# Whole-row vector operations for the gathered expert rows, in place of two half-row operations

A Trainium2 kernel in raw Bass, reviewed for correctness before it was run.

## The reference

~~~python
import math
import jax, jax.numpy as jnp
from jax import lax
import numpy as np
D_MODEL = 2048
BATCH = 1
SEQ = 512
DEPTH = 1
CHUNK = 64
N_PREV_CHUNKS = 8
BAND = N_PREV_CHUNKS + 1
REL_CLIP = 128
A_HEADS = 8
A_HEAD_DIM = 128
A_WIDTH = A_HEADS * A_HEAD_DIM
LRU_WIDTH = 512
LRU_BLOCKS = 8
LRU_BLOCK_DIM = LRU_WIDTH // LRU_BLOCKS
CONV_WIDTH = 4
LRU_C = 8.0
N_MEM = 256
C_HEADS = 4
C_HEAD_DIM = 128
C_WIDTH = C_HEADS * C_HEAD_DIM
MIX_WIDTH = A_WIDTH + LRU_WIDTH + C_WIDTH
IN_WIDTH = 3 * A_WIDTH + 2 * LRU_WIDTH + C_WIDTH
N_BRANCHES = 3
PEER_HEADS = 8
N_KEYS = 128
N_EXPERTS = N_KEYS * N_KEYS
PEER_QDIM = 256
PEER_HALF = PEER_QDIM // 2
PEER_TOPK = 16
TOK_BLOCK = 128
EPS = 1e-6
NEG = -1e30
kernel_name = "hybrid_chunk_attn_rglru_memxattn_peer"
def rms_norm(x, g):
    xf = x.astype(jnp.float32)
    y = xf * lax.rsqrt(jnp.mean(xf * xf, axis=-1, keepdims=True) + EPS)
    return (y * g.astype(jnp.float32)).astype(x.dtype)
def chunk_band_attention(q, k, v, rel_bias):
    B, S, H, Dh = q.shape
    nC = S // CHUNK
    qc = q.reshape(B, nC, CHUNK, H, Dh)
    pad = ((0, 0), (N_PREV_CHUNKS, 0), (0, 0), (0, 0), (0, 0))
    kp = jnp.pad(k.reshape(B, nC, CHUNK, H, Dh), pad)
    vp = jnp.pad(v.reshape(B, nC, CHUNK, H, Dh), pad)
    kb = jnp.concatenate([kp[:, j:j + nC] for j in range(BAND)], axis=2)
    vb = jnp.concatenate([vp[:, j:j + nC] for j in range(BAND)], axis=2)
    s = jnp.einsum('bnqhd,bnkhd->bnhqk', qc, kb).astype(jnp.float32) * (Dh ** -0.5)
    qi = np.arange(CHUNK)[:, None]
    km = np.arange(BAND * CHUNK)[None, :]
    dist = N_PREV_CHUNKS * CHUNK + qi - km
    ridx = np.clip(dist, -REL_CLIP, REL_CLIP) + REL_CLIP
    bias = rel_bias[:, ridx].astype(jnp.float32)
    valid = (np.arange(nC)[:, None] + km // CHUNK) >= N_PREV_CHUNKS
    s = jnp.where(valid[None, :, None, None, :], s + bias[None, None], NEG)
    p = jax.nn.softmax(s, axis=-1).astype(v.dtype)
    o = jnp.einsum('bnhqk,bnkhd->bnqhd', p, vb)
    return o.reshape(B, S, H * Dh)
def rg_lru_branch(xl, gl, conv_w, conv_b, wa, ba, wx, bx, lam):
    B, S, W = xl.shape
    xc = lax.conv_general_dilated(
        xl, conv_w.astype(xl.dtype)[:, None, :], window_strides=(1,),
        padding=[(CONV_WIDTH - 1, 0)], dimension_numbers=('NWC', 'WIO', 'NWC'),
        feature_group_count=W) + conv_b
    xg = xc.reshape(B, S, LRU_BLOCKS, LRU_BLOCK_DIM)
    r = jax.nn.sigmoid(jnp.einsum('bsgi,gij->bsgj', xg, wa).reshape(B, S, W) + ba).astype(jnp.float32)
    i = jax.nn.sigmoid(jnp.einsum('bsgi,gij->bsgj', xg, wx).reshape(B, S, W) + bx).astype(jnp.float32)
    log_a = -LRU_C * r * jax.nn.softplus(-lam.astype(jnp.float32))
    a = jnp.exp(log_a)
    mult = jnp.sqrt(jnp.clip(1.0 - jnp.exp(2.0 * log_a), 1e-12, 1.0))
    u = mult * (i * xc.astype(jnp.float32))
    def combine(l, r_):
        a1, b1 = l
        a2, b2 = r_
        return a1 * a2, a2 * b1 + b2
    _, h = lax.associative_scan(combine, (a, u), axis=1)
    return (h * jax.nn.gelu(gl.astype(jnp.float32))).astype(xl.dtype)
def memory_cross_attention(qc, mem, mem_norm_g, w_mem_kv, xq_g, xk_g):
    B, S, _ = qc.shape
    mn = rms_norm(mem, mem_norm_g)
    kv = mn @ w_mem_kv
    k, v = jnp.split(kv, 2, axis=-1)
    q = rms_norm(qc.reshape(B, S, C_HEADS, C_HEAD_DIM), xq_g)
    k = rms_norm(k.reshape(B, N_MEM, C_HEADS, C_HEAD_DIM), xk_g)
    v = v.reshape(B, N_MEM, C_HEADS, C_HEAD_DIM)
    s = jnp.einsum('bshd,bmhd->bhsm', q, k).astype(jnp.float32) * (C_HEAD_DIM ** -0.5)
    p = jax.nn.softmax(s, axis=-1).astype(v.dtype)
    return jnp.einsum('bhsm,bmhd->bshd', p, v).reshape(B, S, C_WIDTH)
def peer(h, w_peer_q, peer_keys, peer_u, peer_v):
    B, S, D = h.shape
    q = (h @ w_peer_q).reshape(B, S, PEER_HEADS, 2, PEER_HALF)
    s = jnp.einsum('bshcd,hckd->bshck', q, peer_keys).astype(jnp.float32)
    sv, si = lax.top_k(s, PEER_TOPK)
    cand = (sv[..., 0, :, None] + sv[..., 1, None, :]).reshape(B, S, PEER_HEADS, PEER_TOPK * PEER_TOPK)
    cidx = (si[..., 0, :, None] * N_KEYS + si[..., 1, None, :]).reshape(B, S, PEER_HEADS, PEER_TOPK * PEER_TOPK)
    fv, fpos = lax.top_k(cand, PEER_TOPK)
    idx = jnp.take_along_axis(cidx, fpos, axis=-1)
    g = jax.nn.softmax(fv, axis=-1).astype(h.dtype)
    nb = (B * S) // TOK_BLOCK
    xb = h.reshape(nb, TOK_BLOCK, D)
    ib = idx.reshape(nb, TOK_BLOCK, PEER_HEADS, PEER_TOPK)
    gb = g.reshape(nb, TOK_BLOCK, PEER_HEADS, PEER_TOPK)
    def block(args):
        xt, it, gt = args
        u = peer_u[it]
        act = jax.nn.gelu(jnp.einsum('thkd,td->thk', u, xt)) * gt
        return jnp.einsum('thk,thkd->td', act, peer_v[it])
    out = lax.map(block, (xb, ib, gb))
    return out.reshape(B, S, D)
def setup_inputs(seed: int = 0) -> dict:
    key = jax.random.key(seed)
    ks = jax.random.split(key, 32)
    f32 = jnp.float32
    D = D_MODEL
    nrm = lambda k, shape, scale: jax.random.normal(k, shape, f32) * scale
    gain = lambda k, shape: 1.0 + 0.02 * jax.random.normal(k, shape, f32)
    a_init = jax.random.uniform(ks[10], (LRU_WIDTH,), f32, 0.9, 0.999) ** (1.0 / LRU_C)
    lru_lambda = jnp.log(a_init) - jnp.log1p(-a_init)
    w_branch = jnp.concatenate([
        nrm(ks[17], (A_WIDTH, D), A_WIDTH ** -0.5),
        nrm(ks[18], (LRU_WIDTH, D), LRU_WIDTH ** -0.5),
        nrm(ks[19], (C_WIDTH, D), C_WIDTH ** -0.5)], axis=0)
    return {
        "x": nrm(ks[0], (BATCH, SEQ, D), 1.0),
        "mem": nrm(ks[1], (BATCH, N_MEM, D), 1.0),
        "norm1_g": gain(ks[2], (D,)),
        "w_in": nrm(ks[3], (D, IN_WIDTH), D ** -0.5),
        "attn_q_norm_g": gain(ks[4], (A_HEAD_DIM,)),
        "attn_k_norm_g": gain(ks[5], (A_HEAD_DIM,)),
        "rel_bias": nrm(ks[6], (A_HEADS, 2 * REL_CLIP + 1), 0.1),
        "conv_w": nrm(ks[7], (CONV_WIDTH, LRU_WIDTH), CONV_WIDTH ** -0.5),
        "conv_b": nrm(ks[8], (LRU_WIDTH,), 0.02),
        "lru_wa": nrm(ks[9], (LRU_BLOCKS, LRU_BLOCK_DIM, LRU_BLOCK_DIM), LRU_BLOCK_DIM ** -0.5),
        "lru_ba": nrm(ks[11], (LRU_WIDTH,), 0.02),
        "lru_wx": nrm(ks[12], (LRU_BLOCKS, LRU_BLOCK_DIM, LRU_BLOCK_DIM), LRU_BLOCK_DIM ** -0.5),
        "lru_bx": nrm(ks[13], (LRU_WIDTH,), 0.02),
        "lru_lambda": lru_lambda,
        "mem_norm_g": gain(ks[14], (D,)),
        "w_mem_kv": nrm(ks[15], (D, 2 * C_WIDTH), D ** -0.5),
        "xq_norm_g": gain(ks[16], (C_HEAD_DIM,)),
        "xk_norm_g": gain(ks[20], (C_HEAD_DIM,)),
        "w_gate": nrm(ks[21], (D, N_BRANCHES * D), D ** -0.5),
        "b_gate": nrm(ks[22], (N_BRANCHES * D,), 0.02),
        "w_branch": w_branch,
        "w_o": nrm(ks[23], (D, D), D ** -0.5),
        "norm2_g": gain(ks[24], (D,)),
        "w_peer_q": nrm(ks[25], (D, PEER_HEADS * PEER_QDIM), D ** -0.5),
        "peer_keys": nrm(ks[26], (PEER_HEADS, 2, N_KEYS, PEER_HALF), PEER_HALF ** -0.5),
        "peer_u": nrm(ks[27], (N_EXPERTS, D), D ** -0.5),
        "peer_v": nrm(ks[28], (N_EXPERTS, D), 0.5),
    }
def reference(x, mem, norm1_g, w_in, attn_q_norm_g, attn_k_norm_g, rel_bias, conv_w, conv_b,
              lru_wa, lru_ba, lru_wx, lru_bx, lru_lambda, mem_norm_g, w_mem_kv, xq_norm_g, xk_norm_g,
              w_gate, b_gate, w_branch, w_o, norm2_g, w_peer_q, peer_keys, peer_u, peer_v):
    B, S, D = x.shape
    for _ in range(DEPTH):
        h = rms_norm(x, norm1_g)
        proj = h @ w_in
        cuts = np.cumsum([A_WIDTH, A_WIDTH, A_WIDTH, LRU_WIDTH, LRU_WIDTH])
        qa, ka, va, xl, gl, qc = jnp.split(proj, cuts, axis=-1)
        qa = rms_norm(qa.reshape(B, S, A_HEADS, A_HEAD_DIM), attn_q_norm_g)
        ka = rms_norm(ka.reshape(B, S, A_HEADS, A_HEAD_DIM), attn_k_norm_g)
        va = va.reshape(B, S, A_HEADS, A_HEAD_DIM)
        o_a = chunk_band_attention(qa, ka, va, rel_bias)
        o_b = rg_lru_branch(xl, gl, conv_w, conv_b, lru_wa, lru_ba, lru_wx, lru_bx, lru_lambda)
        o_c = memory_cross_attention(qc, mem, mem_norm_g, w_mem_kv, xq_norm_g, xk_norm_g)
        y_a = o_a @ w_branch[:A_WIDTH]
        y_b = o_b @ w_branch[A_WIDTH:A_WIDTH + LRU_WIDTH]
        y_c = o_c @ w_branch[A_WIDTH + LRU_WIDTH:]
        g = jax.nn.sigmoid(h @ w_gate + b_gate).reshape(B, S, N_BRANCHES, D)
        merged = g[:, :, 0] * y_a + g[:, :, 1] * y_b + g[:, :, 2] * y_c
        x = x + merged @ w_o
        x = x + peer(rms_norm(x, norm2_g), w_peer_q, peer_keys, peer_u, peer_v)
    return x
_drawn_inputs = setup_inputs
def setup_inputs(seed=0):
    import zlib
    import numpy as np
    out = dict(_drawn_inputs(seed))
    spreads = {}
    factors = {'attn_q_norm_g': 16.2,
     'attn_k_norm_g': 5.679,
     'rel_bias': 17.588,
     'lru_ba': 56.608,
     'lru_bx': 45.128,
     'mem_norm_g': 5.487,
     'xq_norm_g': 6.82,
     'xk_norm_g': 6.632,
     'b_gate': 5.145,
     'conv_b': 4.222,
     'norm2_g': 4.608}
    for name, (base, spread) in spreads.items():
        noise = np.random.default_rng([zlib.crc32(name.encode()), seed]).standard_normal(out[name].shape)
        drawn = base * np.exp(spread * noise) if base else spread * noise
        out[name] = __import__('jax').numpy.asarray(drawn.astype(out[name].dtype))
    for name, factor in factors.items():
        out[name] = (out[name] * factor).astype(out[name].dtype)
    return out
~~~

## The kernel before

This version passed the check below.

Parts that the change does not touch are left out, as marked.

~~~python
from contextlib import ExitStack
import concourse.bass as bass
import numpy as np
from concourse import mybir
F32 = mybir.dt.float32
U32 = mybir.dt.uint32
F32R = mybir.dt.float32r
ALU = mybir.AluOpType
ACT = mybir.ActivationFunctionType
AX_X = mybir.AxisListType.X
P = 128
D = 2048
KC = D // P
S = 512
TT = S // P
MEM = 256
MT = MEM // P
CHUNK = 64
HA = 8
HC = 4
DH = 128
LC = 4
TAPS = 4
CLIP = 128
NREL = 2 * CLIP + 1
EXT = 3 * P
PH = 8
NKEYS = 128
TOPK = 16
JG = 8
NG = NKEYS // JG
NX = 64
NS = P // NX
TM = S - P
ND = TM - NX
TG = TT - 1
TB = 32
NTB = ND // TB
HT = TB // 4
TAB_PARTS = 8 * NTB
PAIRS = PH * TOPK
EPS = 1e-6
NEG = -1e30
LOWEST = -3.0e38
SCALE = float(DH) ** -0.5
SLOTS = 4
T_MK = 0
T_MV = T_MK + HC
T_LRU = T_MV + 4
T_QK = T_LRU + LC
N_QK = 2 * HA
T_V = T_QK + N_QK
T_QC = T_V + 8
T_MIX = T_QC + HC + LC
T_WO = T_MIX + 4 * KC
T_PQ = T_WO + KC
S_QK = T_QK - T_LRU
S_V = T_V - T_LRU
S_QC = T_QC - T_LRU
S_MIX = T_MIX - T_LRU
S_WO = T_WO - T_LRU
LAG = 4
R_U1 = 3 * PH
R_TAB = R_U1 + JG
R_V = R_TAB + 2 * JG
R_DVE = R_TAB + 1
X_AFTER, EXP_AFTER, ROUTE_AFTER = 5, 5, 6
BANK_U = (2, 3)
HALF_USED = 3 * (T_PQ - T_LRU)
ROWS_U = PAIRS + NX
W_PIECES, G_PIECES = 5, 4
FIRST_ROWS = (1, 1, 1, 1, 1, 1, 1)
G_TURN, T_LAST, N_TURN = 3, 13, 3
U_ROWS = (20, 20, 20)
V_ROWS = (20, 20, 20, 20, 20, 20, 20, 20)
TAIL_NONE = ((4,), (4,), (4,), ())
A_MIX, A_WO, A_PQ = 64, 16, 16
A_ALL = A_MIX + A_WO + A_PQ
A_GATES = A_MIX - 4
A_N = 4
RINGS = 16 * (T_LRU // SLOTS)
QUIET = 12
MIX_TILES = 4 * KC
B_ROWS = tuple(0 if m < QUIET or m in (63, 64) else (1, 2, 2)[m % 3] if m < MIX_TILES else (1, 1, 2, 1)[m % 4]
# ... lines 85 to 87 left out
N_B = sum(B_ROWS)
N_EARLY = N_B + sum(U1_ROWS)
assert N_EARLY % 4 == 0
R_TAIL = R_V + 2 * JG * (NG - LAG)
R_END = R_TAIL + JG * LAG
E_R = 2 * PH
NH = HA + HC
ORDER = (0, 2, 1, 3)
FILLS = 4 * (HC + LC)
# ... lines 97 to 107 left out
FILL_BEFORE, FILL_BEHIND = fills()
# ... lines 109 to 127 left out
def hybrid_block(nc, x_t, mem_t, g1, g2, gmem, head_g, w_memk, w_memv, w_qk, w_lru_in, w_v, rel_rev,
                 lru_w, lru_vec, w_mix, b_gate, w_o, w_pq, keys, w_exp, u_rows, v_rows, out_t):
    ctx = ExitStack()
    with ctx:
        def sb(name, shape, dt=F32):
            return ctx.enter_context(nc.sbuf_tensor(name, shape, dt))
        def sem(name):
            return ctx.enter_context(nc.semaphore(name))
# ... lines 136 to 148 left out
        rinv = sb("rinv", [P, 2, TT])
        QM, KV, QC, GL, XL = 0, 4096, 12288, 14336, 16384
        MK, MV, TZ, Z = 18448, 19472, 20496, 22544
        base = -(-nc.sbuf_base // 64) * 64
        def place(name, kib, dims, dt=F32):
            return nc.alloc_sbuf_tensor_at(name, [P, *dims], dt, offset=base + int(kib * 1024))
        xT = place("xT", 0, [KC, S])
        hT = place("hT", 32, [KC, S])
        ring = [place(f"ring{i}", 64 + 8 * i, [16, P]) for i in range(SLOTS)]
        arena = place("arena", 96, [Z + 4096])
        p_hi = place("p_hi", 80, [16, P], F32R)
        p_lo = place("p_lo", 88, [16, P], F32R)
        norm_hi = place("norm_hi", 0, [KC, S], F32R)
        norm_lo = place("norm_lo", 32, [KC, S], F32R)
        rext = place("rext", 180.0625, [EXT])[0:HA, :]
        mix_hi_b = place("mix_hi_b", 160, [KC, TM], F32R)
        mix_hi_a = place("mix_hi_a", 190.5, [KC, P], F32R)
        mix_lo = [place("mix_lo_a", 96, [HA, S], F32R), place("mix_lo_b", 152, [LC, S], F32R),
                  place("mix_lo_c", 144, [HC, S], F32R)]
        w_hi = [place(f"w_hi{i}", 80 + 16 * i, [16, P], F32R) for i in range(2)]
        w_lo = [place(f"w_lo{i}", 88 + 16 * i, [16, P], F32R) for i in range(2)]
        h_hi = place("h_hi", 32, [KC, S], F32R)
        h_lo = place("h_lo", 112, [KC, TM], F32R)
        h_tok = place("h_tok", 32, [KC, S])[:, :, TM:]
        x_tok = place("x_tok", 180.5, [KC, P])
        g_acc = place("g_acc", 32, [KC, S])[:, :, TM:]
        x_acc2 = place("x_acc2", 180.5, [KC, P])
        ohA = [place("ohA", 0, [KC, S])[:, HT * i:HT * i + HT, TM:] for i in range(2)]
        row_at = (136, 140, 190.5, 194.5)
        ohB = [place(f"ohB{i}", row_at[i], [HT, P]) for i in range(4)]
        wt = [place(f"wt{i}", (144, 164.5)[i], [NKEYS, TB]) for i in range(2)]
        act_hi = [place("act_hi", 156, [JG, TM], F32R)[:, :, :], place("act_hi2", 32, [KC, S], F32R)[:, 0:JG, 0:TM]]
        act_lo = [place("act_lo", 144, [JG, TM], F32R)[:, :, :], place("act_lo2", 32, [KC, S], F32R)[:, JG:, 0:TM]]
        act_in = [place("act_in", 144, [JG, TM])[:, :, :], place("act_in2", 32, [KC, S])[:, JG:, 0:TM]]
        wg = [place("wg", 168, [NTB, JG * TB])[:, :, :], place("wg2", 112, [NTB, JG * TB])[:, :, :]]
        grow = [place(f"grow{i}", row_at[i], [D // 2]) for i in range(4)]
        g_both = place("g_both", 201.75, [PAIRS, 2], U32)
        g_w = place("g_w", 202.75, [PAIRS])
        g_dot = place("g_dot", 203.25, [PAIRS])
        g_twice = place("g_twice", 203.25, [PAIRS])
        g_more = place("g_more", 203.75, [PAIRS])
        g_act = place("g_act", 203.75, [PAIRS])
        g_col = [place(f"g_col{i}", 204.25 + i / 16, [2], U32) for i in range(4)]
        half_rows = [w.rearrange("r (a n) -> (r a) n", a=2) for w in (u_rows, v_rows)]
        gel = [place(f"gel{i}", 198.5 + 1.25 * i, [ND]) for i in range(2)]
        rst = [place(f"rst{i}", 201 + 0.375 * i, [3, TB]) for i in range(2)]
        x_h = place("x_h", 144, [D])
        x_of = place("x_of", 180.75, [PAIRS])
        x_wof = place("x_wof", 181.25, [PAIRS])
        x_twice = place("x_twice", 181.75, [PAIRS])
        x_idx = place("x_idx", 188.5, [NX])
        x_w = place("x_w", 188.75, [NX])
        x_both = place("x_both", 189, [NX, 2], U32)
        x_dot = place("x_dot", 189.5, [NX])
        x_act = place("x_act", 189.75, [NX])
        x_more = place("x_more", 190, [NX])
        x_sel = place("x_sel", 204.5, [NX])
        ident_r = place("ident_r", 204.75, [P], F32R)
        a_raw = [ring[0][:, :, :], ring[1][:, :, :], place("a_raw", 128, [16, P])[:, :, :]]
        a_hi = [place("a_hi", 112, [8, 2 * P], F32R), place("a_hi_p", 80, [8, 2 * P], F32R)]
        a_lo = [place("a_lo", 120, [8, 2 * P], F32R), place("a_lo_p", 88, [8, 2 * P], F32R)]
        sig_a = place("sig_a", 184, [3, S])
        bias_d = [place(f"bias_d{i}", 198.5 + 2 * i, [4, P]) for i in range(2)]
        m_tok = place("m_tok", 136, [D])
        x2_tok = place("x2_tok", 136, [D])
        x_a = place("x_a", 190.5, [KC, P])
        h_pre = place("h_pre", 190.5, [D])
        kys_a = place("kys_a", 190.5, [2 * PH, NKEYS])
        sq_tok = place("sq_tok", 184, [S])
        q_tok = place("q_tok", 184, [S])
        q_feat = place("q_feat", 186, [4, P])
        sc_a = place("sc_a", 136, [4, 4, NKEYS])
        cand_a = place("cand_a", 188.5, [2, TOPK, TOPK])
# ... lines 222 to 292 left out
        bank = [ctx.enter_context(nc.psum_tensor(f"bank{i}", [P, S], F32)) for i in range(8)]
# ... lines 294 to 297 left out
        rel_dram = nc.dram_tensor("rel_ext", [P, HA, EXT], F32)
        table_dram = nc.dram_tensor("tables", [NTB, P, NKEYS * TB], F32).ap()
        x_dram = nc.dram_tensor("x_tokens", [NX, D], F32).ap()
        x2_dram = nc.dram_tensor("x2_tokens", [P, D], F32).ap()
        gel_dram = nc.dram_tensor("gelus", [NKEYS, P, ND], F32).ap()
# ... lines 303 to 354 left out
        ident_ok, tok_mm, tok_copied = sem("ident_ok"), sem("tok_mm"), sem("tok_copied")
        acc_zero, gath_col, gath_free, gath_gelu, gath_act = (
            sem("acc_zero"), sem("gath_col"), sem("gath_free"), sem("gath_gelu"), sem("gath_act"))
        x_ready, x_put, x_mm, x_copied, x_stored = (
# ... lines 359 to 385 left out
        def _(sync):
            def load(tile, src):
# ... lines 388 to 390 left out
                sync.dma_start(slot, src).then_inc(slot_in[tile % SLOTS], 16)
            def row(w, n):
                return w[bass.ds(n, 1)].rearrange("a p n -> p (a n)")
            for q in range(4):
# ... lines 395 to 469 left out
            def store_gelu(e, b):
                sync.wait_ge(u_gelu, e + 1)
                sync.dma_start(gel_dram[bass.ds(e, 1)].rearrange("a p n -> p (a n)"), gel[b][:, :]).then_inc(gel_out[b], 16)
            def query_loads(t, first, last):
                for k in range(6):
# ... lines 475 to 517 left out
            def load_gelus(g, a, pieces=range(G_PIECES)):
                tiles = JG // G_PIECES
                for p in pieces:
                    sync.dma_start(act_in[a][:, tiles * p:tiles * (p + 1), 0:ND],
                                   gel_dram[bass.ds(JG * g + tiles * p, tiles)].rearrange("j p n -> p j n")).then_inc(act_raw[a], 16)
            n = R_TAB + NTB
            store_gelu(n - E_R - 1, 1)
# ... lines 525 to 571 left out
        def _(pool):
# ... lines 573 to 674 left out
            def early_rows(begin, count):
                for i in range(begin, begin + count):
                    for half in range(2):
                        to = 2 * (i % 2) + half
                        pool.wait_ge(gath_free, 2 * i + half + 1)
                        pool.sem_inc(pool_held, 1)
                        pool.indirect_dma_start(grow[to][:, :], None, half_rows[0],
                                                bass.IndirectOffsetOnAxis(g_both[:, i, half:half + 1], 0)).then_inc(gath_in[to], 16)
            pool.wait_ge(branch_ready, KC)
            for m in range(QUIET):
# ... lines 685 to 713 left out
            def column(index, i, b):
                nc.gpsimd.tensor_copy(g_col[b][:, :], index[:, bass.ds(i, 1), :].rearrange("p a h -> p (a h)")).then_inc(gath_col, 1)
            def gather(first, rows, index, t, following=None):
                for b in range(4):
                    pool.wait_ge(gath_col, 4 * t + b + 1 + first)
                    for half in range(2):
                        to = 2 * (b % 2) + half
                        pool.wait_ge(gath_free, 8 * t + 2 * b + half + 1 + 2 * first)
                        pool.sem_inc(pool_held, 1)
                        pool.indirect_dma_start(grow[to][:, :], None, rows,
                                                bass.IndirectOffsetOnAxis(g_col[b][:, half:half + 1], 0)).then_inc(gath_in[to], 16)
                    if following is None or b < 2:
                        column(index, 4 * t + b + 2, (b + 2) % 4)
# ... lines 727 to 742 left out
            gather_all(PAIRS, half_rows[0], x_both, NX, g_both)
            pool.wait_ge(gath_free, 4 + 2 * PAIRS)
            pool.dma_start(g_acc, x2_dram.rearrange("p (a n) -> p a n", a=KC)).then_inc(acc_in, 16)
            gather_all(ROWS_U, half_rows[1], g_both, PAIRS, x_both)
            gather_all(ROWS_U + PAIRS, half_rows[1], x_both, NX, x_both)
        @block.scalar
        def _(act_e):
# ... lines 750 to 851 left out
            act_e.wait_ge(rel_moved, 32)
            act_e.dma_start(tb, bass.AP(rel_dram, P - 1, [[HA * EXT - 1, P], [EXT, HA], [1, 2 * P]])).then_inc(rel_moved, 16)
            for half in range(2):
                for n in range(3):
# ... lines 856 to 861 left out
            def exps(h):
                e = h % 2
                for i in range(TT):
                    if h < HA:
                        q = ORDER[i]
                        act_e.wait_ge(heads.shifted, TT * h + i + 1)
                        f(band_s(e, q), band_s(e, q), ACT.Exp, bias=nmax[:, e, q:q + 1],
                          accum_out=ssum[:, e, q:q + 1]).then_inc(heads.exped, 1)
                    else:
                        act_e.wait_ge(heads.shifted, TT * HA + TT * (h - HA) + (i + 1 if i < 2 else TT))
                        f(cross_s(e, i), cross_ps[i], ACT.Exp, bias=nmax[:, e, i:i + 1], scale=SCALE,
                          accum_out=ssum[:, e, i:i + 1]).then_inc(heads.exped, 1)
            def copies(h):
                if h <= HA:
# ... lines 876 to 939 left out
            def a_second(i):
                act_e.wait_ge(a_wo, i + 1)
                f(x2_tok[:, S * i:S * i + S], bank[1 + i][:, :]).then_inc(x2_ok, 1)
                f(sq_tok[:, :], bank[1 + i][:, :], ACT.Square, accum_out=ss_a[:, i:i + 1]).then_inc(x2_ok, 1)
            def a_queries(j):
                act_e.wait_ge(a_done, A_MIX + A_WO + 4 * j + 4)
# ... lines 946 to 959 left out
            def a_token_copy(g):
                act_e.wait_ge(tok_mm, g + 1)
                f(h_tok[:, 4 * g:4 * g + 4, :], four(6 + g % 2)).then_inc(tok_copied, 1)
            for a in range(A_ALL):
                a_high_part(a)
# ... lines 965 to 1155 left out
            def expert_pair(g, turn=False):
                for q in range(2 * JG):
                    n = 2 * JG * g + q + R_V
                    halves_ahead(n, q % 2, q if q < JG else None)
                    if turn and q == T_LAST:
                        act_e.wait_ge(gath_act, 2)
                        f(g_act[:, :], g_dot[:, :], ACT.Gelu_apprx_tanh).then_inc(gath_gelu, 1)
                        f(x_act[:, :], x_dot[:, :], ACT.Gelu_apprx_tanh).then_inc(gath_gelu, 1)
            act_e.wait_ge(tab_out[0], 16 * (NTB // 2))
            with act_e.Fori(0, G_TURN) as g:
# ... lines 1166 to 1172 left out
        def _(dve):
# ... lines 1174 to 1184 left out
            for i in range(2):
                dve.wait_ge(sq_by_v, 2 + i)
                dve.wait_ge(mem_sq, 1 + i)
                v.tensor_tensor(msq[:, 8:12, :], msq[:, 8:12, :], msq[:, 4 + 8 * i:8 + 8 * i, :], ALU.add).then_inc(sq_by_v, 1)
            dve.wait_ge(sq_by_v, 4)
            v.tensor_tensor(msq[:, 8:10, :], msq[:, 8:10, :], msq[:, 10:12, :], ALU.add).then_inc(sq_by_v, 1)
            dve.wait_ge(mem_in[3], 32)
            def diagonals(dst, number, done, tiles, here):
# ... lines 1193 to 1215 left out
            for q in range(1, 4):
                dve.wait_ge(x_sq, q + 1)
                if q > 1:
                    dve.wait_ge(sq_by_v, q + 4)
                v.tensor_tensor(xsq[:, 0:4, :], xsq[:, 0:4, :], xsq[:, 4 * q:4 * q + 4, :], ALU.add).then_inc(sq_by_v, 1)
            for k in range(HC):
                head_norm(k, mk[:, k, :], MEM, hgain[:, 3:4], k + 1)
# ... lines 1223 to 1245 left out
            step(v.tensor_scalar(z, lam, -4.0, 0.0, ALU.mult, ALU.max))
            v.tensor_tensor(sp[:, 5, :], s4, z, ALU.add).then_inc(lam_ok, 1)
            for k in range(LC):
                dve.wait_ge(lin_copied, k + 1)
# ... lines 1250 to 1286 left out
            dve.wait_ge(bias_ok, 1)
            def shift(e, q, row, scale, done):
                step(v.reduce_max(smax[:, e, q:q + 1], row, AX_X))
                v.tensor_scalar(nmax[:, e, q:q + 1], smax[:, e, q:q + 1], scale, None, ALU.mult).then_inc(done, 1)
            def take(h):
# ... lines 1292 to 1299 left out
                for i, q in enumerate(ORDER):
                    dve.wait_ge(heads.scores, TT * h + max(i + 1, 2))
                    near = max(q - 1, 0) * P
                    w = (q + 1) * P
                    row = band_s(e, q)
                    if near:
                        st.did(v.tensor_scalar(row[:, 0:near], band_ps[q][:, 0:near], SCALE, tb[:, h, 0:1], ALU.mult, ALU.add))
                    v.scalar_tensor_tensor(out=row[:, near:w], in0=band_ps[q][:, near:w], scalar=SCALE,
                                           in1=tb[:, h, 2 * P - (w - near):], op0=ALU.mult, op1=ALU.add
                                           ).then_inc(heads.taken, 1)
                    if near:
                        st.wait()
                    dve.wait_ge(heads.taken, TT * h + i + 1)
                    shift(e, q, row, -1.0, heads.shifted)
            def scale(h):
                e = h % 2
# ... lines 1316 to 1367 left out
            def a_merge(nb):
                dve.wait_ge(y_used, 3 * nb + 3)
                step(v.tensor_tensor(sig_a[:, 0, :], sig_a[:, 0, :], sig_a[:, 1, :], ALU.add))
                v.tensor_tensor(m_tok[:, S * nb:S * nb + S], sig_a[:, 0, :], sig_a[:, 2, :], ALU.add).then_inc(merged_ok, 1)
            def a_merged_low(g):
                part = slice(4 * g, 4 * g + 4)
# ... lines 1374 to 1424 left out
            def top_pair(j):
# ... lines 1426 to 1428 left out
                step(v.tensor_tensor(cand_a[:, :, :, :], sv_a[:, :, 0, :].unsqueeze(3).to_broadcast([P, 2, TOPK, TOPK]),
                                     sv_a[:, :, 1, :].unsqueeze(2).to_broadcast([P, 2, TOPK, TOPK]), ALU.add))
                best16([(cand_a[:, e, :, :].rearrange("p a b -> p (a b)"), fv_a[:, e, :], fpos_a[:, e, :]) for e in range(2)])
                st.did(v.tensor_tensor(route_a[:, 2, 2 * j:2 * j + 2, :], fv_a[:, :, :], fv_a[:, :, :], ALU.max))
# ... lines 1433 to 1436 left out
                    dve.wait_ge(pq_scores, 4)
                for side, which in ((0, fa_a), (1, fb_a)):
                    st.did(v.tensor_tensor(pick_a[:, side, :, :], which[:, :].unsqueeze(2).to_broadcast([P, 2 * TOPK, TOPK]),
                                           iota[:, 0:TOPK].unsqueeze(1).to_broadcast([P, 2 * TOPK, TOPK]), ALU.is_equal))
                st.wait()
                for side in range(2):
                    pk = pick_a[:, side, :, :].rearrange("p (e k) n -> p e k n", e=2)
                    st.did(v.tensor_tensor(pk, pk, si_a[:, :, side, :].unsqueeze(2).to_broadcast([P, 2, TOPK, TOPK]), ALU.mult))
                st.wait()
                for side in range(2):
                    st.did(v.reduce_sum(route_a[:, side, 2 * j:2 * j + 2, :],
                                        pick_a[:, side, :, :].rearrange("p (e k) n -> p e k n", e=2), AX_X))
                st.wait()
            def row_index():
                gi, gj = (route_a[:, w, :, :].rearrange("p h k -> p (h k)") for w in range(2))
                for half in range(2):
                    step(v.tensor_scalar(g_twice[:, :], gj, 2.0, float(half), ALU.mult, ALU.add))
                    step(v.scalar_tensor_tensor(out=g_both[:, :, half], in0=gi, scalar=2.0 * NKEYS, in1=g_twice[:, :],
                                                op0=ALU.mult, op1=ALU.add))
                dve.sem_inc(gath_free, 4)
            def shift_scores():
                gv = route_a[:, 2, :, :]
                step(v.reduce_max(top_a[:, :], gv, AX_X))
                v.tensor_tensor(gv, gv, top_a[:, :].unsqueeze(2).to_broadcast([P, PH, TOPK]), ALU.subtract).then_inc(g_shift, 1)
            def share_scores():
                gv = route_a[:, 2, :, :]
                dve.wait_ge(g_exp, 1)
                step(v.reduce_sum(sum_a[:, :], gv, AX_X))
                step(v.reciprocal(top_a[:, :], sum_a[:, :]))
                step(v.tensor_tensor(g_w[:, :].rearrange("p (h k) -> p h k", h=PH), gv,
                                     top_a[:, :].unsqueeze(2).to_broadcast([P, PH, TOPK]), ALU.mult))
            def half_row(n, b, half):
                to = 2 * b + half
                dve.wait_ge(gath_in[to], 8 * n + 16 - 8 * b)
                return grow[to][:, :].rearrange("p (a n) -> p a n", a=KC // 2)
            halves = [slice(half * (KC // 2), (half + 1) * (KC // 2)) for half in range(2)]
            def a_dot(n, b, tok, sums, i, some=range(2)):
                for half in some:
                    row = half_row(n, b, half)
                    v.scalar_tensor_tensor(out=row, in0=row, scalar=1.0, in1=tok[:, halves[half], :], op0=ALU.mult,
                                           op1=ALU.mult, accum_out=sums[half][:, bass.ds(i, 1)]).then_inc(gath_free, 1)
            def half_dot(n):
                a_dot(n // 2, n // 2 % 2, h_tok, (g_dot, g_more), n // 2, (n % 2,))
            def an_add(n, b, acc, by, i):
                for half in range(2):
                    row, to = half_row(n, b, half), acc[:, halves[half], :]
                    dve.wait_ge(gath_free, 2 * n + half + 3)
                    v.scalar_tensor_tensor(out=to, in0=row, scalar=by[:, bass.ds(i, 1)], in1=to, op0=ALU.mult, op1=ALU.add
                                           ).then_inc(gath_free, 1)
            def dot(i, b):
                a_dot(i, b, h_tok, (g_dot, g_more), i)
            def x_row_dot(i, b):
                a_dot(i + PAIRS, b, x_tok, (x_dot, x_more), i)
            def gather_add(i, b):
                an_add(i + ROWS_U, b, g_acc, g_act, i)
            def x_row_add(i, b):
                an_add(i + ROWS_U + PAIRS, b, x_acc2, x_act, i)
            def a_u_row(i):
                if i < PAIRS:
                    dot(i, i % 2)
                else:
                    x_row_dot(i - PAIRS, i % 2)
                if i == PAIRS - 1:
                    dve.wait_ge(x_put, 48 * NS)
            def merge(c):
                dve.wait_ge(tile_done, 4 * c + T_MIX + 4)
                for b in range(3):
                    dve.wait_ge(gate_ok, 3 * c + b + 3 * A_N + 1)
                    v.tensor_tensor(sig[:, b, :], sig[:, b, :], bank[3 + b][:, 0:TM], ALU.mult).then_inc(y_used, 1)
                dve.wait_ge(y_used, 3 * c + 3 * A_N + 3)
                st.did(v.tensor_tensor(sig[:, 0, :], sig[:, 0, :], sig[:, 1, :], ALU.add))
                st.wait()
                v.tensor_tensor(merged[:, bass.ds(c, 1), :].rearrange("p a s -> p (a s)"), sig[:, 0, :], sig[:, 2, :],
                                ALU.add).then_inc(merged_ok, 1)
            def merged_low(c):
                dve.wait_ge(m_hi_ok, A_N + c + 1)
                v.tensor_tensor(h_lo[:, c, :], merged[:, c, :], h_hi[:, c, 0:TM].bitcast(F32), ALU.subtract
                                ).then_inc(m_ready, 1)
            def low_quarter(m, q):
                number, part = S_MIX + m, slice(4 * q, 4 * q + 4)
                dve.wait_ge(quarter_hi, 4 * number + q + 1)
                v.tensor_tensor(p_lo[:, part, :], ring[number % 2][:, part, :], p_hi[:, part, :].bitcast(F32), ALU.subtract
                                ).then_inc(quarter_lo, 1)
            def slot(m):
                first = 2 * sum(B_ROWS[:m])
                for q in range(4):
                    low_quarter(m, q)
                    for n in range(first + 2 * B_ROWS[m] * q // 4, first + 2 * B_ROWS[m] * (q + 1) // 4):
                        half_dot(n)
            def add_x(k):
                dve.wait_ge(tile_done, T_WO + k + 1)
                dve.wait_ge(x_in[k // 4], 32)
                v.tensor_tensor(xT[:, k, 0:TM], xT[:, k, 0:TM], bank[k % 4][:, 0:TM], ALU.add).then_inc(x2_ok, 1)
            def square(k):
                to = sqx if k else sumsq
                dve.wait_ge(x2_ok, 2 * A_N + k + 1)
                ins = v.tensor_tensor(to[:, :], xT[:, k, 0:TM], xT[:, k, 0:TM], ALU.mult)
                if k:
                    step(ins)
                    dve.wait_ge(x2_sum, k)
                    ins = v.tensor_tensor(sumsq[:, :], sumsq[:, :], sqx[:, :], ALU.add)
                ins.then_inc(x2_sum, 1)
            for j in range(2):
# ... lines 1540 to 1595 left out
            with dve.Fori(0, PH // 2) as t:
                st.loop(t, 2 * (15 * TG + 10))
                for e in range(2):
# ... lines 1599 to 1603 left out
                    step(v.tensor_tensor(cand, sv[:, e, 0, :, :].unsqueeze(3).to_broadcast([P, TG, TOPK, TOPK]),
                                         sv[:, e, 1, :, :].unsqueeze(2).to_broadcast([P, TG, TOPK, TOPK]), ALU.add))
                    best16([(cand[:, m, :, :].rearrange("p a b -> p (a b)"), fv[:, m, :], fpos[:, m, :]) for m in range(TG)])
                    st.did(v.tensor_tensor(route[:, 2, :, bass.ds(2 * t + e, 1), :].rearrange("p m a k -> p m (a k)"),
                                           fv, fv, ALU.max))
                    pos = fpos.rearrange("p a b -> p (a b)")
# ... lines 1610 to 1619 left out
                    for side in range(2):
                        dst = route[:, side, :, bass.ds(2 * t + e, 1), :].rearrange("p m a k -> p m (a k)")
                        st.did(v.reduce_sum(dst, pick[:, side, :, :].rearrange("p (m k) n -> p m k n", m=TG), AX_X))
                    st.wait()
# ... lines 1624 to 1626 left out
            v.tensor_tensor(gv, gv, gmx.unsqueeze(2).to_broadcast([P, TG * PH, TOPK]), ALU.subtract).then_inc(g_shift, 1)
            for i in range(N_B, N_B + U1_FIRST):
                a_u_row(i)
            dve.wait_ge(g_exp, 2)
# ... lines 1631 to 1634 left out
            step(v.tensor_scalar(x_twice[:, :], xj, 2.0, None, ALU.mult))
            step(v.scalar_tensor_tensor(out=x_of[:, :], in0=xi, scalar=2.0 * NKEYS, in1=x_twice[:, :], op0=ALU.mult, op1=ALU.add))
            dve.sem_inc(x_ready, 1)
            v.tensor_copy(x_wof[:, :], xw).then_inc(x_ready, 1)
            v.reduce_sum(x_sel[:, :], ident[:, :].rearrange("p (s t) -> p t s", s=NS), AX_X).then_inc(x_ready, 1)
            for i in range(N_B + U1_FIRST, N_EARLY):
                a_u_row(i)
            dve.wait_ge(route_copied, 3)
# ... lines 1643 to 1647 left out
            def one_hots(t, b, first):
                v.tensor_copy(rst[b][:, :, :], routeT[:, :, bass.ds(2 * TB * t + TB * b, TB)]).then_inc(oh_i, 1)
                for q in range(4):
                    k = 8 * t + 4 * b + q
# ... lines 1652 to 1673 left out
            v.tensor_copy(x_both[:, :, 0], x_idx[:, :]).then_inc(x_ready, 1)
            v.tensor_scalar(x_both[:, :, 1], x_idx[:, :], 1.0, None, ALU.add).then_inc(x_ready, 1)
            dve.sem_inc(y_added, KC)
            def low_half(b, n, half):
# ... lines 1678 to 1689 left out
            def add_outputs(n, q):
                dve.wait_ge(tile_done, n + T_PQ + 1)
                for c in (2 * q, 2 * q + 1):
                    v.tensor_tensor(xT[:, c, 0:ND], xT[:, c, 0:ND], bank[4 + c % 4][:, 0:ND], ALU.add).then_inc(y_added, 1)
            def experts(g, gathered):
                for q in range(2 * JG):
                    n = 2 * JG * g + q + R_V
                    low_half(q % 2, n + 2, 0)
                    if q < JG:
                        if q == 0:
                            dve.wait_ge(wg_in[0], 16 * W_PIECES * (g + 1))
                        dve.wait_ge(u_gelu, JG * (g + LAG) + q + 1)
                        weigh(g, 0, q)
                    else:
                        add_outputs(n, q - JG)
                    low_half(q % 2, n + 2, 1)
                    if isinstance(g, int) and g == NG - LAG - 1 and 3 <= q - JG < 7:
                        weigh_ahead(0, q - JG)
                    gathered(g, q)
            def weigh_ahead(k, q):
                a = (k + 1) % 2
                if q == 3:
                    dve.wait_ge(wg_in[a], 16 * W_PIECES * (k // 2 + 1 if a else NG - LAG + (k + 1) // 2))
                    dve.wait_ge(act_raw[a], 16 * G_PIECES * (k // 2 + 1 if a else (k + 1) // 2))
                for j in (2 * (q - 3), 2 * (q - 3) + 1):
                    weigh(NG - LAG + k, a, j)
            def dots(g, q):
                first = N_EARLY + len(FIRST_ROWS) + sum(U_ROWS[:g])
                for i in range(first + U_ROWS[g] * q // (2 * JG), first + U_ROWS[g] * (q + 1) // (2 * JG)):
                    a_u_row(i)
            def add_row(m):
                if m < PAIRS:
                    gather_add(m, m % 2)
                else:
                    x_row_add(m - PAIRS, m % 2)
            def turn(g, q):
                if q < T_LAST:
                    first = N_EARLY + len(FIRST_ROWS) + sum(U_ROWS)
                    for i in range(first + (ROWS_U - first) * q // T_LAST, first + (ROWS_U - first) * (q + 1) // T_LAST):
                        a_u_row(i)
                    if q == T_LAST - 1:
                        dve.wait_ge(gath_free, 4 + 2 * ROWS_U)
                        v.tensor_tensor(g_dot[:, :], g_dot[:, :], g_more[:, :], ALU.add).then_inc(gath_act, 1)
                        v.tensor_tensor(x_dot[:, :], x_dot[:, :], x_more[:, :], ALU.add).then_inc(gath_act, 1)
                        v.memset(x_acc2[:, :, :], 0.0).then_inc(acc_zero, 1)
                    return
                if q == T_LAST:
                    dve.wait_ge(gath_gelu, 2)
                    v.tensor_tensor(g_act[:, :], g_act[:, :], g_w[:, :], ALU.mult).then_inc(gath_act, 1)
                    v.tensor_tensor(x_act[:, :], x_act[:, :], x_w[:, :], ALU.mult).then_inc(gath_act, 1)
                    dve.wait_ge(gath_act, 4)
                    dve.wait_ge(acc_zero, 1)
                    dve.wait_ge(acc_in, 16)
                    return
                left = 2 * JG - 1 - T_LAST
                for i in range(N_TURN * (q - T_LAST - 1) // left, N_TURN * (q - T_LAST) // left):
                    add_row(i)
            def added(g, q):
                k = g - G_TURN - 1
                first = N_TURN + sum(V_ROWS[:k])
                for i in range(first + V_ROWS[k] * q // (2 * JG), first + V_ROWS[k] * (q + 1) // (2 * JG)):
                    add_row(i)
            done = N_EARLY
            for n in range(R_TAB + NTB + 1, R_V + 2):
                if n < R_V:
                    low(n % 2, n + 1)
                else:
                    for half in range(2):
                        low_half(n % 2, n, half)
                for i in range(done, done + FIRST_ROWS[n - R_TAB - NTB - 1]):
                    a_u_row(i)
                    done = i + 1
            for g in range(NG - LAG):
                experts(g, dots if g < G_TURN else turn if g == G_TURN else added)
            done = N_TURN + sum(V_ROWS)
            for k in range(LAG):
                for q in range(JG):
                    n = R_TAIL + JG * k + q
                    if n + 2 < R_END:
                        low_half(q % 2, n + 2, 0)
# ... lines 1770 to 1779 left out
            for b in range(2):
                v.tensor_tensor(xT[:, 8 * b:8 * b + 8, ND:TM], xT[:, 8 * b:8 * b + 8, ND:TM],
                                bank[4 + b][:, :].rearrange("p (a n) -> p a n", a=8), ALU.add).then_inc(tail_added, 1)
            for b in range(4):
                dve.wait_ge(tail_tr, b + 2)
# ... lines 1785 to 1787 left out
        def _(pe):
# ... lines 1789 to 1893 left out
            for half in range(2):
                if half:
                    pe.wait_ge(head_rt, HC + N_QK)
                for n in range(4):
                    wh, wl = (w[:, :, :].rearrange("p (c a) b -> p c (a b)", c=4) for w in (p_hi, p_lo))
                    for c in range(4):
                        pe.wait_ge(quarter_lo, 4 * (S_V + 4 * half + n) + c + 1)
                        for m in range(TT):
                            if half == 0 and n == 0 and c == 0:
                                pe.wait_ge(head_sq, HC + N_QK - TT + m + 1)
                            tok = slice(m * P, (m + 1) * P)
                            ins = split_mm(bank[4 * half + m][:, :], norm_hi[:, 4 * n + c, tok], norm_lo[:, 4 * n + c, tok],
                                           wh[:, c, :], wl[:, c, :], n == 0 and c == 0, n == 3 and c == 3)
# ... lines 1907 to 1981 left out
            for h in range(NH):
# ... lines 1983 to 1989 left out
                mix_head(h)
            def a_part(a, to, of_hi, of_lo, closes=True):
                for c in range(8):
                    if c % 4 == 0:
# ... lines 1994 to 2019 left out
            def a_branch_tiles(nb):
                for n in range(4):
# ... lines 2022 to 2025 left out
                    a_part(16 * nb + 12 + n, branch_to, lambda k: mix_hi_a[:, k, :], lambda k: branch_lo[k][:, TM:])
            def a_turn(src, g, to):
                for t in range(4):
                    ins = nc.tensor.transpose(bank[to][:, P * t:P * t + P], src[:, S * g + P * t:S * g + P * t + P], ident[:, :])
# ... lines 2030 to 2295 left out
            for k in range(LAG):
                v_products(NG - LAG + k, (k + 1) % 2, R_TAIL + JG * k)
            pe.wait_ge(gath_free, 4 + 4 * ROWS_U)
            pe.wait_ge(x_ready, 3)
            pe.wait_ge(y_added, KC * NG + 14)
# ... lines 2301 to 2342 left out
def kernel(**inputs):
# ... lines 2344 to 2347 left out
    args = [nc.dram_tensor(n, v.shape, mybir.dt.from_np(v.dtype), kind="ExternalInput").ap() for n, v in arrays.items()]
    out_t = nc.dram_tensor("out_t", (P, KC, S), F32, kind="ExternalOutput").ap()
# ... lines 2350 to 2354 left out
~~~

## The change

The gathered expert rows still arrive as two half-row gathers into adjacent buffers. VectorE now treats each adjacent pair as one 2048-element row, so each dot product or accumulate is one instruction instead of two, which saves the fixed cost per instruction. Rows handled during the early slots keep their half-row dots, because those are spread finely between other work. Only those rows still need their two partial sums added before the gelu.

~~~diff
--- before.py
+++ after.py
@@ -181,8 +181,9 @@
         act_lo = [place("act_lo", 144, [JG, TM], F32R)[:, :, :], place("act_lo2", 32, [KC, S], F32R)[:, JG:, 0:TM]]
         act_in = [place("act_in", 144, [JG, TM])[:, :, :], place("act_in2", 32, [KC, S])[:, JG:, 0:TM]]
         wg = [place("wg", 168, [NTB, JG * TB])[:, :, :], place("wg2", 112, [NTB, JG * TB])[:, :, :]]
         grow = [place(f"grow{i}", row_at[i], [D // 2]) for i in range(4)]
+        whole_row = [place(f"row{i}", row_at[2 * i], [KC, P]) for i in range(2)]
         g_both = place("g_both", 201.75, [PAIRS, 2], U32)
         g_w = place("g_w", 202.75, [PAIRS])
         g_dot = place("g_dot", 203.25, [PAIRS])
         g_twice = place("g_twice", 203.25, [PAIRS])
@@ -1469,25 +1470,30 @@
                 to = 2 * b + half
                 dve.wait_ge(gath_in[to], 8 * n + 16 - 8 * b)
                 return grow[to][:, :].rearrange("p (a n) -> p a n", a=KC // 2)
             halves = [slice(half * (KC // 2), (half + 1) * (KC // 2)) for half in range(2)]
-            def a_dot(n, b, tok, sums, i, some=range(2)):
-                for half in some:
-                    row = half_row(n, b, half)
-                    v.scalar_tensor_tensor(out=row, in0=row, scalar=1.0, in1=tok[:, halves[half], :], op0=ALU.mult,
-                                           op1=ALU.mult, accum_out=sums[half][:, bass.ds(i, 1)]).then_inc(gath_free, 1)
+            def row_in(n, b):
+                for half in range(2):
+                    dve.wait_ge(gath_in[2 * b + half], 8 * n + 16 - 8 * b)
+                return whole_row[b][:, :, :]
+            def a_dot(n, b, tok, sums, i):
+                row = row_in(n, b)
+                v.scalar_tensor_tensor(out=row, in0=row, scalar=1.0, in1=tok[:, :, :], op0=ALU.mult, op1=ALU.mult,
+                                       accum_out=sums[:, bass.ds(i, 1)]).then_inc(gath_free, 2)
             def half_dot(n):
-                a_dot(n // 2, n // 2 % 2, h_tok, (g_dot, g_more), n // 2, (n % 2,))
+                i, half = n // 2, n % 2
+                row = half_row(i, i % 2, half)
+                v.scalar_tensor_tensor(out=row, in0=row, scalar=1.0, in1=h_tok[:, halves[half], :], op0=ALU.mult,
+                                       op1=ALU.mult, accum_out=(g_dot, g_more)[half][:, i:i + 1]).then_inc(gath_free, 1)
             def an_add(n, b, acc, by, i):
-                for half in range(2):
-                    row, to = half_row(n, b, half), acc[:, halves[half], :]
-                    dve.wait_ge(gath_free, 2 * n + half + 3)
-                    v.scalar_tensor_tensor(out=to, in0=row, scalar=by[:, bass.ds(i, 1)], in1=to, op0=ALU.mult, op1=ALU.add
-                                           ).then_inc(gath_free, 1)
+                row, to = row_in(n, b), acc[:, :, :]
+                dve.wait_ge(gath_free, 2 * n + 4)
+                v.scalar_tensor_tensor(out=to, in0=row, scalar=by[:, bass.ds(i, 1)], in1=to, op0=ALU.mult, op1=ALU.add
+                                       ).then_inc(gath_free, 2)
             def dot(i, b):
-                a_dot(i, b, h_tok, (g_dot, g_more), i)
+                a_dot(i, b, h_tok, g_dot, i)
             def x_row_dot(i, b):
-                a_dot(i + PAIRS, b, x_tok, (x_dot, x_more), i)
+                a_dot(i + PAIRS, b, x_tok, x_dot, i)
             def gather_add(i, b):
                 an_add(i + ROWS_U, b, g_acc, g_act, i)
             def x_row_add(i, b):
                 an_add(i + ROWS_U + PAIRS, b, x_acc2, x_act, i)
@@ -1728,10 +1734,9 @@
                     for i in range(first + (ROWS_U - first) * q // T_LAST, first + (ROWS_U - first) * (q + 1) // T_LAST):
                         a_u_row(i)
                     if q == T_LAST - 1:
                         dve.wait_ge(gath_free, 4 + 2 * ROWS_U)
-                        v.tensor_tensor(g_dot[:, :], g_dot[:, :], g_more[:, :], ALU.add).then_inc(gath_act, 1)
-                        v.tensor_tensor(x_dot[:, :], x_dot[:, :], x_more[:, :], ALU.add).then_inc(gath_act, 1)
+                        v.tensor_tensor(g_dot[:, 0:N_B], g_dot[:, 0:N_B], g_more[:, 0:N_B], ALU.add).then_inc(gath_act, 2)
                         v.memset(x_acc2[:, :, :], 0.0).then_inc(acc_zero, 1)
                     return
                 if q == T_LAST:
                     dve.wait_ge(gath_gelu, 2)
~~~

## The check

The check is the build for the chip, then a run in the instruction-level simulator with its race detector on. The run must end, and the outputs must be finite and agree with the reference within bounds. The ways it can end:

A. it passes
B. a data race: two accesses to the same memory (SBUF, PSUM or DRAM) that nothing orders, a PSUM bank conflict among them
C. a semaphore race: a wait that different increments can meet, or an increment or clear that is not ordered with a wait and can change what the wait sees
D. deadlock or hang: instructions wait on each other for ever, whether the build finds the cycle, the simulator stops, or the run times out
E. NaN or inf turns up in an output or on the way
F. wrong values: finite, but they differ from the reference by more than the check allows
G. a read of memory that was never written or still holds another tile's data, or an access out of bounds
H. the build refuses the kernel: no space, an operand or instruction that the hardware rules do not allow, or a check of the builder such as low-precision accumulation
I. the chip stops the program with an error

## The review, before the run

**Aliasing of the new tiles.** `row_at` is (136, 140, 190.5, 194.5) and each `grow` is 1024 fp32, or 4 KiB. `whole_row[0]` starts at 136 and covers 136–144, which is `grow[0]` plus `grow[1]`. `whole_row[1]` covers 190.5–198.5, which is `grow[2]` plus `grow[3]`. Half 0 holds the first 1024 elements of the row and half 1 the rest. The `[KC, P]` view therefore matches `tok[:, halves[half], :]` from before, and `gel` at 198.5 is not reached.

**DMA writes against VectorE reads.** `row_in` waits on both `gath_in[2*b + half]` for `8 * n + 16 - 8 * b`. For n = 5, b = 1 that is 48, three DMAs of 16 on that buffer for rows 1, 3 and 5. The x and V phases add `PAIRS` = 128, `ROWS_U` = 192 or 320, all even, so parity and count hold.

**Buffer release.** `gath_free` starts at 4 by `dve.sem_inc(gath_free, 4)`. After row i it stands at 4 + 2(i+1) in either scheme.
- Pool's gather for row i+2 waits for 2i+5 and 2i+6. A whole row jumps from 2i+4 to 2i+6, after both halves were consumed, so half 0 is never released early.
- Only VectorE increments this semaphore, in order. Waits of 1 to 4 were already met by one jump of 4.
- VectorE needs both halves of row n. Pool issues both after row n-2, so there is no cycle.

**Phase borders.**
- `pool.wait_ge(gath_free, 4 + 2 * PAIRS)` is reached only by the last `h_tok` dot, so overwriting it as `g_acc` is ordered.
- TensorE's wait for `4 + 4 * ROWS_U` equals the total of 384 rows at 2 each, plus 4.

**Accumulate chain.** `an_add` waits for `2 * n + 4`, which is 4 + 2(n-1) + 2: the previous row is complete. Each add to `g_acc` or `x_acc2` follows the one before it. For n = 192 the wait is 388, the end of the U phase.

**Partial sums.** `slot` runs `half_dot` over exactly 2·`N_B` halves, so `g_more` is written in columns 0 to `N_B`-1. Later calls shown start at `N_B` and put the full sum in `g_dot` or `x_dot`. The combining add reads only `0:N_B`, so the unwritten part of `g_more` and all of `x_more` are never read. Dropping the `x_dot` add is right.

**`gath_act`.** The add gives 2, then two multiplies give 3 and 4. ScalarE waits for 2 and VectorE for 4. ScalarE's read of `x_dot` is ordered: VectorE waits for `gath_free` 388 before it issues the add that signals. `g_act` aliases `g_more`, but ScalarE writes it only after that add has finished.

**Shapes and numerics.** All operands are `[P, 16, 128]`; `h_tok` and `g_acc` have row step S. Rank and dtype are as before, and every operand starts at partition 0. The accumulates are elementwise the same. The dots differ only in fp32 summation order.

**Least trusted place.** `.then_inc(gath_free, 2)` and `.then_inc(gath_act, 2)` on compute instructions deserve the least trust. The Trainium skill's overview gives 1 as the increment for compute semaphores, and every visible compute `then_inc` before used 1. `dve.sem_inc(gath_free, 4)` shows larger steps on the same semaphore, but as a separate instruction. An increment by a larger immediate is most likely accepted, since `then_inc` takes a value. The remaining doubt is hidden code that still uses `g_more`, `x_more` or the old `some` argument.

Chances: A 0.86, B 0.03, C 0.02, D 0.02, E 0.01, F 0.02, G 0.01, H 0.03, I 0.00.

Forecast: A

## The result

The version read memory that it had not written, or went out of bounds.

~~~text
RuntimeError: Attempt to read data for sbuf tensor row0_96 (id: 67) accessed memory that's potentially conflicting with
  - grow0_92 (line 154, 
~~~

## The repair

A later version passed the same check. Against the failing version:

~~~diff
--- before.py
+++ after.py
@@ -175,20 +175,20 @@
         x_acc2 = place("x_acc2", 180.5, [KC, P])
         ohA = [place("ohA", 0, [KC, S])[:, HT * i:HT * i + HT, TM:] for i in range(2)]
         row_at = (136, 140, 190.5, 194.5)
         ohB = [place(f"ohB{i}", row_at[i], [HT, P]) for i in range(4)]
         wt = [place(f"wt{i}", (144, 164.5)[i], [NKEYS, TB]) for i in range(2)]
         act_hi = [place("act_hi", 156, [JG, TM], F32R)[:, :, :], place("act_hi2", 32, [KC, S], F32R)[:, 0:JG, 0:TM]]
         act_lo = [place("act_lo", 144, [JG, TM], F32R)[:, :, :], place("act_lo2", 32, [KC, S], F32R)[:, JG:, 0:TM]]
         act_in = [place("act_in", 144, [JG, TM])[:, :, :], place("act_in2", 32, [KC, S])[:, JG:, 0:TM]]
         wg = [place("wg", 168, [NTB, JG * TB])[:, :, :], place("wg2", 112, [NTB, JG * TB])[:, :, :]]
-        grow = [place(f"grow{i}", row_at[i], [D // 2]) for i in range(4)]
-        whole_row = [place(f"row{i}", row_at[2 * i], [KC, P]) for i in range(2)]
+        whole_row = [place(f"grow{i}", row_at[2 * i], [KC, P]) for i in range(2)]
+        grow = [whole_row[i // 2][:, 8 * (i % 2):8 * (i % 2) + 8, :].rearrange("p a n -> p (a n)") for i in range(4)]
         g_both = place("g_both", 201.75, [PAIRS, 2], U32)
         g_w = place("g_w", 202.75, [PAIRS])
         g_dot = place("g_dot", 203.25, [PAIRS])
         g_twice = place("g_twice", 203.25, [PAIRS])
         g_more = place("g_more", 203.75, [PAIRS])
         g_act = place("g_act", 203.75, [PAIRS])
         g_col = [place(f"g_col{i}", 204.25 + i / 16, [2], U32) for i in range(4)]
         half_rows = [w.rearrange("r (a n) -> (r a) n", a=2) for w in (u_rows, v_rows)]
         gel = [place(f"gel{i}", 198.5 + 1.25 * i, [ND]) for i in range(2)]
~~~

## Why

**The fault.** One region of SBUF has two separate tensors, and the bytes are written through one and read through the other.

- Unchanged line: `grow = [place(f"grow{i}", row_at[i], [D // 2]) for i in range(4)]` makes four tensors of 4 KiB.
- Added line: `whole_row = [place(f"row{i}", row_at[2 * i], [KC, P]) for i in range(2)]` makes two more tensors of 8 KiB over the same addresses.

`place` returns `nc.alloc_sbuf_tensor_at(...)`. Each call therefore makes a new tensor with its own name; it does not make a view of an existing one. The simulator refuses a VectorE read of bytes that still belong to an earlier tile, even where the addresses agree exactly.

**Order of events.**
1. Pool gathers a half row with `pool.indirect_dma_start(grow[to][:, :], ...)`. The bytes at 136–140 KiB now belong to `grow0`, and those at 140–144 KiB to `grow1`.
2. VectorE passes the two waits of `row_in` and takes `whole_row[b][:, :, :]`.
3. `a_dot` passes that as `in0=row`. For `b` = 0 this reads tensor `row0` over 136–144 KiB, and nothing has written those gathered bytes through `row0`.
4. The simulator stops with `Attempt to read data for sbuf tensor row0_96`, and the first conflicting tensor listed is `grow0_92`.

The suffixes fit the order of placement: `grow0` to `grow3` would be 92 to 95, and `row0` is 96. The data had landed and the waits were right; only the name was wrong. `half_dot` does not have this fault, because it reads through `half_row`, which returns `grow[to]`, the tensor that was written. `an_add` takes its row from the same `row_in`, so it would have met the same refusal later (not run).

**The repair.** Two lines change:

`whole_row = [place(f"grow{i}", row_at[2 * i], [KC, P]) for i in range(2)]`

`grow = [whole_row[i // 2][:, 8 * (i % 2):8 * (i % 2) + 8, :].rearrange("p a n -> p (a n)") for i in range(4)]`

There are now two tensors, and the half rows are slices of them. Eight blocks of 128 fp32 make 4 KiB, so the four slices start at 136, 140, 190.5 and 194.5 KiB as before. A gather into `grow[0]` or `grow[1]` writes tensor `whole_row[0]`, and a whole-row dot reads that same tensor. The move of the name `grow{i}` to the whole rows is incidental; the shared tensor is what matters.

No address, wait, increment or instruction order changes, and this version passed. That rules out a missing wait as the cause. As far as bytes go, the repair satisfies the check without moving any data. It does also make the declared tensors agree with the real use of the memory, so write and read can be followed as one tensor. The printed diff holds nothing unrelated to the fault.

**Not settled.** The tool text is cut off after its first conflicting entry, so it does not show whether `grow1` is listed too. It names no instruction. The row at which the run stopped cannot be counted out, because part of `B_ROWS` and some code after the early slots are left out. The name `row0` fits an even row taken by `a_dot`.

## On a chip

Most likely it would do no harm on a chip, and only the checker objects: the SBUF page of the Trainium skill says an engine operand is a start address with steps and counts, so two tensor names over the same bytes read the same data. The waits on `gath_in` order the gathers before the reads, and the repaired version passed with those waits and the same addresses. No run on a chip is shown.

## The review in hindsight

The review missed the fault and gave G a chance of 0.01. The step that went wrong is under "Aliasing of the new tiles": "`whole_row[0]` starts at 136 and covers 136–144, which is `grow[0]` plus `grow[1]`", followed by "The `[KC, P]` view therefore matches". The address arithmetic is right, but it is not a view. It was assumed that equal addresses make a read through the second name legal.

Two lines showed before any run that it is a second tensor: `return nc.alloc_sbuf_tensor_at(...)` in `place`, and the added line that calls `place` again. The next question was which tensor the gather writes, and `pool.indirect_dma_start(grow[to][:, :], ...)` answers it: never `whole_row`. The printed code also has the safe pattern, in `a_raw`, whose first two entries are `ring[0][:, :, :]` and `ring[1][:, :, :]`, views of existing tensors.

The place named as least trusted, the increments of 2 on compute instructions, did not fail this check: the repair keeps them and passed. No run on a chip shows whether the rule of 1 matters there. The review's counts of `gath_in`, `gath_free` and `gath_act` were not contradicted either, since the repair touches none of those waits.

## What to carry to other kernels

When a change adds a second tensor over memory that already has one, match addresses first and then ask through which tensor the bytes are written and through which they are read. The simulator ties bytes to the tensor that wrote them, so a VectorE read through another allocation at the same address is refused even when every wait is right. To access a buffer both whole and in parts, allocate the whole once and take the parts as slices of it or as views rearranged within the free dimensions.
